# A change to a kernel

A Trainium2 kernel in Tile. Each change is traced through the code before it is run; then its result is given, and at the end why.

## The inputs

From the reference program:

~~~python
D_MODEL = 1024
BATCH = 1
SEQ = 512
DEPTH = 1
GDN_HEADS = 4
GDN_HEAD_DIM = 128
GDN_WIDTH = GDN_HEADS * GDN_HEAD_DIM
GDN_CONV = 4
GDN_CHUNK = 64
S5_GROUP = 16
S5_GROUPS = 32
S5_WIDTH = S5_GROUPS * S5_GROUP
S5_STATE = 64
DIFF_HEADS = 4
DIFF_HEAD_DIM = 64
DIFF_V_DIM = 2 * DIFF_HEAD_DIM
DIFF_WIDTH = DIFF_HEADS * DIFF_V_DIM
Q_BLOCK = 128
MIX_WIDTH = GDN_WIDTH + S5_WIDTH + DIFF_WIDTH
IN_SIZES = (GDN_WIDTH, GDN_WIDTH, GDN_WIDTH, GDN_WIDTH, GDN_HEADS, GDN_HEADS,
            S5_WIDTH,
            DIFF_HEADS * 2 * DIFF_HEAD_DIM, DIFF_HEADS * 2 * DIFF_HEAD_DIM, DIFF_WIDTH)
IN_WIDTH = sum(IN_SIZES)
D_FF = 2816
FFN_CONV = 3
EPS = 1e-6
_first_inputs = first_inputs
_narrow_inputs = first_inputs
DEPTH_2 = 2
D_MIX = 1024
MLA_HEADS = 6
MLA_Q_RANK = 256
MLA_KV_RANK = 128
MLA_NOPE = 64
MLA_ROPE = 32
MLA_V = 64
ROPE_THETA = 10000.0
POOL_WINDOWS = (2, 4, 8, 16)
POOL_GROUP = 64
POOL_WIDTH = POOL_GROUP * len(POOL_WINDOWS)
FOX_HEADS = 6
BLOCK_Q = 128
def setup_inputs(seed=0):
    out = dict(first_inputs(seed))
    for name, value in second_inputs(seed + 1).items():
        if name != "x":
            out[name + "_2"] = value
    return out
def setup_inputs(seed=0):
    import zlib
    import numpy as np
    out = dict(_drawn_inputs(seed))
    spreads = {}
    factors = {'ffn1_norm_2': 8.0,
     'ffn1_w_gu_2': 8.0,
     'ffn1_w_down_2': 8.0,
     'mix_norm_2': 8.0,
     'w_in_2': 8.0,
     'q_a_norm_2': 64.0,
     'w_q_b_2': 8.0,
     'kv_a_norm_2': 64.0,
     'w_kv_b_2': 8.0,
     'pool_w_2': 8.0,
     'pool_scale_2': 8.0,
     'fox_b_f_2': 200.0,
     'w_out_2': 8.0,
     'ffn2_norm_2': 21.374,
     'ffn2_w_gu_2': 8.0,
     'ffn2_w_down_2': 8.0,
     'final_norm_2': 22.764}
    for name, (base, spread) in spreads.items():
        noise = np.random.default_rng([zlib.crc32(name.encode()), seed]).standard_normal(out[name].shape)
        drawn = base * np.exp(spread * noise) if base else spread * noise
        out[name] = __import__('jax').numpy.asarray(drawn.astype(out[name].dtype))
    for name, factor in factors.items():
        out[name] = (out[name] * factor).astype(out[name].dtype)
    return out
~~~

## The kernel

This version passes the check below. Parts that the changes do not touch are left out, as marked.

~~~python
import math
from contextlib import ExitStack
import numpy as np
import concourse.bass as bass
import concourse.tile as tile
from concourse import mybir
F32 = mybir.dt.float32
F32R = mybir.dt.float32r
AF = mybir.ActivationFunctionType
ALU = mybir.AluOpType
PSUM = bass.MemoryType.PSUM
S = 512
# ... lines 13 to 17 left out
BIG = 1e30
# ... lines 19 to 28 left out
class Cols:
    def __init__(self):
        self.parts, self.at, self.n = [], {}, 0
    def add(self, name, a):
        a = np.asarray(a, np.float32)
        self.at[name] = (self.n, a.shape[1])
        self.parts.append(a)
        self.n += a.shape[1]
    def array(self):
        return np.ascontiguousarray(np.concatenate(self.parts, axis=1))
def by_feature(v):
    return v.reshape(-1, 128).T
def constants():
    i = np.arange(128)
    a = Cols()
    a.add("ident", np.eye(128))
    causal = np.zeros((128, 512))
    causal[:, 384:] = np.where(i[None, :] <= i[:, None], 0.0, -BIG)
    a.add("causal", causal)
    small = np.ones((128, 3))
    small[:, 0] = math.pi / 2
    small[:, 1] = np.where(i < 64, -1.0, 1.0)
    a.add("small", small)
    g = Cols()
# ... lines 53 to 67 stand in the diff
    s.add("chunk", np.broadcast_to(np.arange(64), (128, 64)))
    sel = np.zeros((8, 4, 128), np.float32)
    for n in range(4):
        sel[[n, n + 4], n] = 1.0
    r = Cols()
    inv = np.power(np.float32(10000.0), (-np.arange(0, 32, 2, dtype=np.float32) / np.float32(32)), dtype=np.float64)
    ang = np.arange(S, dtype=np.float32)[None, :] * inv.astype(np.float32)[:, None]
    cos = np.cos(ang.astype(np.float64))
    sin = np.sin(ang.astype(np.float64))
    one = np.ones((64, S))
    cc = np.concatenate([cos, cos])
    ss = np.concatenate([-sin, sin])
    r.add("rq", np.concatenate([cc, ss, one]))
# ... lines 81 to 88 stand in the diff
    invw = np.zeros((128, 2))
    for q in range(4):
        rows = slice(64 * (q % 2), 64 * (q % 2) + 64)
        cnt[rows, 16 * (q // 2):16 * (q // 2) + 16] = (np.float32(1) / np.minimum(t + 1, WINDOWS[q]).astype(np.float32))
        invw[rows, q // 2] = 1.0 / WINDOWS[q]
    r.add("cnt", cnt)
    r.add("invw", invw)
    selA = np.zeros((128, 6))
    selB = np.zeros((128, 6))
    for h in range(6):
        selA[96 + h, h] = 8.0
# ... lines 100 to 106 stand in the diff
    def units(w):
        k, n = w.shape
        return np.ascontiguousarray(w.reshape(k // 128, 128, n // 128, 128).transpose(2, 1, 0, 3))
    def up_units(w):
        u = units(w)
        return np.ascontiguousarray(np.stack([u[:22], u[22:]], axis=1).reshape(44, 128, 8, 128))
    A["x"] = I["x"][0]
    w = I["w_in"][0]
    zero = np.zeros((D, 120), w.dtype)
    cols = []
    for h in range(4):
        for base in (2568, 3080, 3592):
            cols.append(w[:, base + 128 * h:base + 128 * h + 128])
    for q in range(4):
        cols.append(w[:, 2056 + 128 * q:2056 + 128 * q + 128])
    cols.append(np.concatenate([w[:, 2048:2056], zero], axis=1))
    for h in range(4):
        for base in (0, 512, 1024, 1536):
# ... lines 125 to 131 stand in the diff
        A[name + "_up"] = up_units(up)
        A[name + "_d0"] = units(down[:HALF[0] * 128])
        A[name + "_d1"] = units(down[HALF[0] * 128:])
    ffn("f0", I["ffn_w_up"][0], I["ffn_w_down"][0])
    for l in range(2):
        ffn(f"f1{l}", I["ffn1_w_gu_2"][l], I["ffn1_w_down_2"][l])
        ffn(f"f2{l}", I["ffn2_w_gu_2"][l], I["ffn2_w_down_2"][l])
        w = I["w_in_2"][l]
        z58 = np.zeros((D, 26), w.dtype)
        kr = w[:, 384:416]
        f = w[:, 1824:1830]
        mixed = np.concatenate([kr, kr, f, z58, f, z58], axis=1)
        A[f"w_in2{l}"] = units(np.concatenate(
# ... lines 145 to 148 left out
        A[f"w_qb{l}"] = units(np.concatenate([rope, swap, nope], axis=2).reshape(256, 768))
# ... lines 150 to 153 left out
        A[f"wo_mla{l}"] = units(wo2[0:384])
        A[f"wo_pool{l}"] = units(wo2[384:640])
        A[f"wo_fox{l}"] = units(wo2[640:1024])
# ... lines 157 to 162 left out
    p = Cols()
# ... lines 164 to 190 left out
        p.add("lam_" + n, rows(I["diff_lambda_" + n][0]))
    A["cols"] = p.array()
    s = Cols()
    two = lambda a, b: np.concatenate([a, b], axis=0)
    flat = lambda a: a.reshape(64, -1)
    bre, bim = (flat(I[n][0].transpose(1, 0, 2)) for n in ("s5_b_re", "s5_b_im"))
    cre, cim = (flat(I[n][0].transpose(2, 0, 1)) for n in ("s5_c_re", "s5_c_im"))
    s.add("P", two(bre, bim))
    s.add("Q", two(bim, bre))
    s.add("R", two(cre, cim))
    s.add("T", two(cim, cre))
    s.add("lre", two(I["s5_lambda_re"][0].T, I["s5_lambda_re"][0].T))
# ... lines 203 to 211 stand in the diff
class Net:
    def __init__(self, ctx, tc, A, at, out):
        self.tc, self.nc, self.A, self.out = tc, tc.nc, A, out
        self.at = at
        pool = lambda name, bufs, **k: ctx.enter_context(tc.tile_pool(name=name, bufs=bufs, **k))
        self.const = pool("const", 1)
        self.xp = pool("xp", 1)
        self.xgp = pool("xgp", 1)
        self.wraw = pool("wraw", 3)
        self.whl = pool("whl", 2)
        self.tmp = pool("tmp", 2)
        self.bc = pool("bc", 1)
        self.cs = pool("cs", 3)
        self.dram = pool("dram", 1, space=bass.MemoryType.DRAM)
        self.xT = [self.x_slot("xT", k) for k in range(KD)]
    def scope(self, es, name, bufs, **k):
        return es.enter_context(self.tc.tile_pool(name=name, bufs=bufs, reuse_waits="tile", **k))
    def psum(self, es, pp, ps, po):
        self.pp = self.scope(es, "pp", pp, space=PSUM)
        self.pm = self.scope(es, "pm", ps, space=PSUM)
        self.pa = self.scope(es, "pa", po, space=PSUM) if po else None
    def x_slot(self, name, k):
        return self.xp.tile([128, S], F32, name=f"{name}{k}", tag=f"xT{k}")
    def consts(self, pool, key):
        n = self.at[key].n
        t = pool.tile([128, n], F32, name=key, tag=key)
        self.nc.gpsimd.dma_start(out=t, in_=self.A[key])
        return {k: t[:, o:o + w] for k, (o, w) in self.at[key].at.items()}
    def ps(self):
        return self.pm.tile([128, S], F32, name="ps", tag="ps")
# ... lines 242 to 247 left out
    def ts(self, out, a, s1, op0, s2=None, op1=None, eng=None):
        kw = {} if op1 is None else dict(op1=op1)
        (eng or self.nc.vector).tensor_scalar(out=out, in0=a, scalar1=s1, scalar2=s2, op0=op0, **kw)
    def stt(self, out, a, s, b, op0, op1):
        self.nc.vector.scalar_tensor_tensor(out=out, in0=a, scalar=s, in1=b, op0=op0, op1=op1)
    def act(self, out, a, func, **kw):
        self.nc.scalar.activation(out=out, in_=a, func=func, **kw)
    def split_of(self, pool, src, name, scale=None, bufs=None):
        h = pool.tile([128, S], F32R, name=name + "h", tag=name + "h", bufs=bufs)
        l = pool.tile([128, S], F32R, name=name + "l", tag=name + "l", bufs=bufs)
        self.split_into(h, l, src, scale)
        return h, l
    def split_into(self, h, l, src, scale=None):
# ... lines 261 to 263 left out
        else:
            self.act(h, src, AF.Copy, scale=scale)
            self.stt(l, src, scale, h.bitcast(F32), ALU.mult, ALU.subtract)
    def weights(self, src, kt):
        n = kt * 128
        raw = self.wraw.tile([128, 8 * 128], F32, name="wr", tag="wr")
        self.nc.sync.dma_start(out=raw[:, :n], in_=src.rearrange("p k n -> p (k n)"))
        h = self.whl.tile([128, 8 * 128], F32R, name="wh", tag="wh")
# ... lines 272 to 287 left out
    def weave(self, parts, until=lambda: False):
        now = 0.0
        live = [[0.0, p[0], n, p[1], p[2] if len(p) > 2 else None] for n, p in enumerate(parts)]
        while live and not until():
            ok = [f for f in live if f[4] is None or f[4]()]
            assert ok, "parts wait for each other"
            due = [f for f in ok if f[0] <= now]
            f = min(due, key=lambda f: (f[1], f[2])) if due else min(ok, key=lambda f: (f[0], f[1], f[2]))
            now = max(now, f[0])
            try:
                r = next(f[3])
            except StopIteration:
                live.remove(f)
                continue
            if callable(r):
                f[0], f[4] = now, r
            else:
                now += r[0]
                f[0], f[4] = now + r[1], None
        return [(f[1], f[3], f[4]) for f in live]
# ... lines 308 to 313 left out
    def take(self, slots, n=1):
# ... lines 315 to 318 left out
    def rstd_steps(self, tiles, scale, eps, pool=None, tag="rstd", bufs=None):
# ... lines 320 to 323 left out
        v = self.c4("cv")
# ... lines 325 to 327 left out
        yield from self.spread(p, r)
        out = (pool or self.bc).tile([128, S], F32, name=tag, tag=tag, bufs=bufs)
# ... lines 330 to 332 left out
    def c4(self, tag, shape=(128, 4), dt=F32):
        return self.cs.tile(list(shape), dt, name=tag, tag=tag)
    def squares(self, tiles, eng=None):
        acc = None
        for t in tiles:
            t, scale = t if isinstance(t, tuple) else (t, 1.0)
            sq = self.tmp.tile([128, S], F32, name="sq", tag="sq")
            self.act(sq, t, AF.Square, scale=scale)
            if acc is None:
                acc = sq
            else:
                new = self.tmp.tile([128, S], F32, name="acc", tag="acc")
                self.tt(new, acc, sq, ALU.add, eng=eng or self.nc.gpsimd)
                acc = new
# ... lines 347 to 351 left out
    def rsqrt(self, v):
        M = ALU.mult
        g, r, t = self.c4("cg", dt=mybir.dt.int32), self.c4("cr"), self.c4("ct")
        self.ts(g, v.bitcast(mybir.dt.int32), -0.5, M, 1597463007.0, ALU.add)
        cur = g.bitcast(F32)
        for _ in range(3):
            self.tt(t, cur, cur, M)
            self.stt(t, t, -0.5, v, M, M)
            self.stt(r, t, 1.5, cur, ALU.add, M)
            cur = r
        return r
    def spread(self, p, r):
# ... lines 364 to 370 left out
        for n in range(4):
            self.mm(p[:, n * 128:n * 128 + 128], self.sel[:, n], rT)
# ... lines 373 to 380 left out
    def add_product(self, src, xs, scale=None):
        self.at_once(self.add_steps(src, xs, scale))
    def add_steps(self, src, xs, scale=None):
        for o in range(KD):
            p = self.product(src[o], xs)
            if scale is None:
                self.tt(self.xT[o], p, self.xT[o], ALU.add)
            else:
                self.stt(self.xT[o], p, scale, self.xT[o], ALU.mult, ALU.add)
            yield 0.65 * len(xs), 0
    def transposed(self, blocks, rows=128):
        p = self.ps()
        for n, b in enumerate(blocks):
            self.nc.tensor.transpose(p[:, n * 128:n * 128 + rows], b, self.ident[:rows, :rows])
        return p
    def run(self):
        nc = self.nc
        c = self.consts(self.const, "cst_a")
# ... lines 399 to 404 stand in the diff
            self.ffn(f"f1{l}", self.col[f"ffn1_norm{l}"], scale=0.5, before=None if l else self.col["final"])
            self.second_mixing(l)
            self.ffn(f"f2{l}", self.col[f"ffn2_norm{l}"], scale=0.5, last=(l == 1))
    def ffn(self, name, gain, scale=None, conv=False, before=None, last=False):
        A, nc = self.A, self.nc
        with ExitStack() as es:
            self.psum(es, 5, 3, 0)
            gp, fp = self.scope(es, "gp", 14), self.scope(es, "fp", 2)
            if before is None:
                xs = self.gained(gain)
                r = self.rstd(self.xT, 1.0 / D, EPS)
# ... lines 416 to 420 left out
            if last:
                self.fin = self.scope(es, "fin", 1)
            i = 0
            for half in range(2):
                gs = []
                for _ in range(HALF[half]):
# ... lines 427 to 440 left out
                    gs.append(self.split_of(gp, g, "gs"))
                    i += 1
                if last and half == 1:
                    self.finish(self.add_steps(A[f"{name}_d{half}"], gs, scale), fp)
                else:
                    self.add_product(A[f"{name}_d{half}"], gs, scale)
    def two_norms(self, gain):
        M = ALU.mult
        p, v = self.ps(), self.c4("cv")
# ... lines 450 to 454 left out
        p, v = self.ps(), self.c4("cv")
        self.sums(p, [acc2])
        self.stt(v, p[:, 0:4], 1.0 / D, r1, M, M)
# ... lines 458 to 467 left out
        for k in range(KD):
            self.stt(self.xT[k], self.xT[k], gain[:, k:k + 1], out[1], M, M)
        return out[0]
    def finish(self, steps, fp):
        nc, M = self.nc, ALU.mult
        ot = self.fin.tile([128, 4, D], F32, name="ot")
        acc, sq = None, None
        for k, _ in enumerate(steps):
            sq = self.tmp.tile([128, S], F32, name="sq", tag="sq")
            self.act(sq, self.xT[k], AF.Square)
            if k < KD - 1:
                if acc is not None:
                    new = self.tmp.tile([128, S], F32, name="acc", tag="acc")
                    self.tt(new, acc, sq, ALU.add, eng=nc.gpsimd)
                    sq = new
                acc = sq
# ... lines 484 to 487 left out
        p, v = self.ps(), self.c4("cv")
        self.sums(p, [acc, sq])
# ... lines 490 to 497 left out
    def conv3(self, fp, p, r, i, tag):
        taps = self.col["ffn_conv"][:, 3 * i:3 * i + 3]
        pad = fp.tile([128, S + 2], F32, name="pad" + tag, tag="pad" + tag)
        self.nc.gpsimd.memset(pad[:, 0:2], 0.0)
        self.tt(pad[:, 2:], p, r, ALU.mult)
        c = fp.tile([128, S], F32, name="cv" + tag, tag="cv" + tag)
        self.act(c, pad[:, 2:], AF.Identity, scale=taps[:, 2:3], bias=self.col["ffn_conv_b"][:, i:i + 1])
        self.stt(c, pad[:, 1:S + 1], taps[:, 1:2], c, ALU.mult, ALU.add)
        self.stt(c, pad[:, 0:S], taps[:, 0:1], c, ALU.mult, ALU.add)
        return c
    def softmax(self, ap, small, p, n, scale):
        e = ap.tile([128, S], F32, name="e", tag="e", bufs=self.n_e)
# ... lines 510 to 516 left out
    def attend(self, ap, small, room, qT, kT, vtok, scale, po, rows):
        yield from self.take(room, 4)
        es = []
        for qb in range(4):
# ... lines 521 to 527 left out
            es.append(e)
            yield 0.21 * (qb + 1), 0
        for qb in range(4):
            yield from self.pv(ap, es[qb], qb, vtok, po[rows, qb * 128:qb * 128 + 128])
            room.n += 1
    def pv(self, ap, a, qb, vtok, out):
        n = (qb + 1) * 128
        pt = self.transposed([a[:, kb * 128:kb * 128 + 128] for kb in range(qb + 1)])
        at = ap.tile([128, S], F32, name="at", tag="at", bufs=2)
        self.nc.scalar.copy(out=at[:, :n], in_=pt[:, :n])
        yield 0.06 * (qb + 1), 0.8
        for kb in range(qb + 1):
            self.mm(out, vtok(kb), at[:, kb * 128:kb * 128 + 128], start=(kb == 0), stop=(kb == qb))
        yield 0.21 * (qb + 1), 0
# ... lines 542 to 548 stand in the diff
                dp, small = self.scope(es, "dfp", 1), self.scope(es, "dfs", 8)
                sp = self.scope(es, "s5p", 1)
                self.first_load(sp)
                away = [self.dram.tile([128, S], F32, name=f"xd{k}", tag=f"xd{k}") for k in range(KD)]
                for k in range(KD):
                    self.nc.sync.dma_start(out=away[k], in_=self.xT[k])
                with self.tc.tile_pool(name="s5r", bufs=1, reuse_waits="tile") as pr:
# ... lines 556 to 571 stand in the diff
        nc.gpsimd.dma_start(out=sel, in_=self.A["sel"])
        self.sel = self.const.tile([8, 4, 128], F32R, name="selr")
        nc.gpsimd.tensor_copy(out=self.sel, in_=sel)
        blocks = []
        for n in range(4):
            src = self.A["x"][n * 128:n * 128 + 128]
            if n < 3:
                t = self.wraw.tile([128, D], F32, name="wr", tag="wr")
                nc.sync.dma_start(out=t, in_=src)
                blocks.append([t[:, :S], t[:, S:]])
            else:
                t = [sp.tile([128, S], F32, name=f"su{i}", tag=f"su{i}") for i in range(2)]
# ... lines 584 to 586 left out
        ps = [f() for f in (self.ps, self.ps, self.ps, self.ps, self.po, self.po)]
        ps += [self.pp.tile([128, S], F32, name="pp", tag="pp") for _ in range(2)]
        v2, v = self.c4("v2", (128, 4, 2)), self.c4("cv")
        self.xs = [tuple(self.xgp.tile([128, S], F32R, name=f"xg{c}{k}", tag=f"xg{c}{k}") for c in "hl")
                   for k in range(KD)]
        for n in range(4):
            for i in range(2):
                sq = self.tmp.tile([128, S], F32, name="acc", tag="acc")
                self.act(sq, blocks[n][i], AF.Square, accum_out=v2[:, n, i:i + 1])
# ... lines 596 to 598 left out
            if n % 2:
                c = slice(n * 128 - 128, n * 128 + 128)
                for k in range(KD):
                    (h, l), g = self.xs[k], gain[:, k:k + 1]
                    self.act(h[:, c], ps[k][:, c], AF.Copy, scale=g)
                    nc.vector.tensor_copy(out=self.xT[k][:, c], in_=ps[k][:, c])
                    self.stt(l[:, c], self.xT[k][:, c], g, h[:, c].bitcast(F32), ALU.mult, ALU.subtract)
        self.tt(v, v2[:, :, 0], v2[:, :, 1], ALU.add)
        self.ts(v, v, 1.0 / D, ALU.mult, EPS, ALU.add)
        p = self.ps()
        self.at_once(self.spread(p, self.rsqrt(v)))
        self.r = self.bc.tile([128, S], F32, name="rstd", tag="rstd")
# ... lines 611 to 619 stand in the diff
        t = pool.tile([128, S], F32, name=tag, tag=tag, bufs=bufs)
        self.tt(t, p, self.r, ALU.mult)
        return t
    def diff_lambda(self, small):
        nc = self.nc
        lam = small.tile([128, 8], F32, name="lam", tag="lam", bufs=1)
        junk = small.tile([128, 64], F32, name="junk", tag="junk", bufs=1)
        for n, (a, b) in enumerate((("q1", "k1"), ("q2", "k2"))):
            nc.vector.tensor_tensor_reduce(out=junk, in0=self.col["lam_" + a], in1=self.col["lam_" + b],
                                           op0=ALU.mult, op1=ALU.add, scale=1.0, scalar=0.0, accum_out=lam[:, n:n + 1])
        self.act(lam[:, 2:4], lam[:, 0:2], AF.Exp)
        self.tt(lam[:, 4:5], lam[:, 3:4], lam[:, 2:3], ALU.subtract)
        self.ts(lam[:, 5:6], lam[:, 4:5], -LAM_INIT, ALU.add)
        return lam[:, 5:6]
    def diff(self, dp, small, lane, nlam, outs):
        nc = self.nc
        for h in (lane, lane + 2):
            slot = lambda name, k: self.x_slot(name, 4 * lane + k)
            ts = []
            for c, name in enumerate(("dq", "dk", "dv")):
                ts.append(slot(name, c))
                self.tt(ts[-1], self.proj(3 * h + c), self.r, ALU.mult)
# ... lines 642 to 644 left out
            vt = slot("dvt", 3).rearrange("p (n v) -> p n v", n=4)
            nc.scalar.copy(out=vt, in_=pv.rearrange("p (n v) -> p n v", n=4))
            yield 0.25, 0
            po = self.po()
            for qb in range(4):
                n = (qb + 1) * 128
                es = []
                for c in range(2):
# ... lines 653 to 655 left out
                    es.append(self.softmax(dp, small, p, n, 0.125))
                rs = small.tile([128, 2], F32, name="rs", tag="rs")
                nc.vector.reciprocal(out=rs[:, 0:1], in_=es[0][1])
                nc.vector.reciprocal(out=rs[:, 1:2], in_=es[1][1])
                self.tt(rs[:, 1:2], rs[:, 1:2], nlam, ALU.mult)
                a = es[0][0]
                self.ts(a[:, :n], a[:, :n], rs[:, 0:1], ALU.mult)
                self.stt(a[:, :n], es[1][0][:, :n], rs[:, 1:2], a[:, :n], ALU.mult, ALU.add)
                yield 0.42 * (qb + 1), 3.0
                yield from self.pv(dp, a, qb, lambda kb: vt[:, kb, :], po[:, qb * 128:n])
            oT = slot("do", 2)
            nc.scalar.copy(out=oT, in_=po)
            rr = yield from self.rstd_steps([oT], 1.0 / 128, EPS, tag=f"rstd{2 + lane}")
            self.stt(oT, oT, self.col["diff_norm"], rr, ALU.mult, ALU.mult)
            self.ts(oT, oT, 1.0 - LAM_INIT, ALU.mult)
            outs.append((h, self.split_of(self.op, oT, "g")))
    def reduced(self, pool, x, shape, tag):
# ... lines 673 to 675 left out
        for c in (TWO_PI_A, TWO_PI_B, TWO_PI_C):
            self.stt(x, n, -c, x, ALU.mult, ALU.add)
        self.ts(x, x, PI_CAP, ALU.min, -PI_CAP, ALU.max)
    def exp_exact(self, pool, x, shape, tag):
# ... lines 680 to 682 left out
        M, A = ALU.mult, ALU.add
# ... lines 684 to 687 left out
        for c in (LN2_A, LN2_B):
            self.stt(x, n, -c, x, M, A)
        self.ts(p, x, 1.0 / 5040.0, M)
        for d in (720.0, 120.0, 24.0, 6.0, 2.0, 1.0):
            self.stt(p, p, 1.0 / d, x, A, M)
        self.stt(x, p, 1.0, e.bitcast(F32), A, M)
    def sincos(self, pool, x, shape, tag):
        sn = pool.tile(shape, F32, name=tag + "s", tag=tag + "s")
        cs = pool.tile(shape, F32, name=tag + "c", tag=tag + "c")
        self.act(sn, x, AF.Sin)
        self.stt(cs, x, -1.0, x, ALU.mult, ALU.max)
        self.act(cs, cs, AF.Sin, scale=-1.0, bias=self.halfpi)
        return sn, cs
    def s5_tables(self, sp, pr):
        nc = self.nc
        M = ALU.mult
        K = self.consts(sp, "cst_s")
        P = self.consts(pr, "s5")
# ... lines 706 to 717 left out
        mult = K["mult"].unsqueeze(2).to_broadcast(sh)
# ... lines 719 to 721 left out
        sn, cs = self.sincos(pr, fl(ang), [128, 512], "an")
        self.tt(mag, a.unsqueeze(1).to_broadcast(sh), mult, M)
        self.exp_exact(pr, fl(mag), [128, 512], "an")
        pre = sp.tile(sh, F32, name="pre", tag="pre")
        pim = sp.tile(sh, F32, name="pim", tag="pim")
        v3 = lambda t: t.rearrange("p (a b) -> p a b", a=16)
        self.tt(pre, mag, v3(cs), M)
        self.tt(pim, mag, v3(sn), M)
        th8 = sp.tile([128, 2, 32], F32, name="th8", tag="th8")
# ... lines 731 to 733 left out
        c1 = v3(cs)[:, 6, :]
# ... lines 735 to 744 left out
        self.stt(nr, sh2, -2.0, nr, M, ALU.add)
# ... lines 746 to 759 left out
        t512 = lambda tag, pool=sp: pool.tile([128, 32, 16], F32, name=tag, tag=tag)
# ... lines 761 to 776 left out
        return K, th8, pre, pim, B1, B2, C1, C2
    def s5(self, sp, sq, tables, outs):
        nc = self.nc
        M = ALU.mult
        K, th8, pre, pim, B1, B2, C1, C2 = tables
        uts, ys = [], []
        for i in range(4):
            uts.append(self.scaled(sp, self.proj(12 + i), f"su{i}"))
            yield 5.2, 0
        pool = nc.gpsimd
        for i in range(4):
# ... lines 788 to 792 left out
            t4 = lambda tag, bufs=1: sq.tile(sh4, F32, name=tag, tag=tag, bufs=bufs)
            def cmul(tag, j0, m1, m2, eng, bufs=1):
                w, t = t4(tag, bufs), t4("w4t")
# ... lines 796 to 800 left out
            W = cmul("W", 8, C1, C2, pool)
# ... lines 802 to 804 left out
            KT = sq.tile([128, 8, 128], F32, name="KT", tag="KT")
            for q in range(2):
# ... lines 807 to 810 left out
                self.tt(KT[:, 4 * q:4 * q + 4, :], p.rearrange("p (j c) -> p j c", j=4),
                        K["bd16"].unsqueeze(1).to_broadcast([128, 4, 128]), M)
            self.stt(KT[:, 7, :], self.ident, self.col["s5_d"][:, i:i + 1], KT[:, 7, :], M, ALU.add)
            WT = sq.tile([128, 8, 128], F32, name="WT", tag="WT")
# ... lines 815 to 819 left out
            ut = sq.tile([64, 8, 8, 16], F32, name="ut", tag="w4j")
# ... lines 821 to 831 left out
            U = sq.tile([128, 8, 64], F32, name="U", tag="z0")
            nc.scalar.copy(out=U, in_=p.rearrange("p (g c) -> p g c", g=8))
            shc = [128, 8, 64]
            ca = sq.tile([128, 512], F32, name="ca", tag="ca")
            v8 = lambda t: t.rearrange("p (g c) -> p g c", g=8)
            self.tt(v8(ca), th8[:, 0, G].unsqueeze(2).to_broadcast(shc),
                    K["chunk"].unsqueeze(1).to_broadcast(shc), M)
            self.reduced(sq, ca, [128, 512], "ca")
            sn, cs = self.sincos(sq, ca, [128, 512], "ca")
            rho = sq.tile([128, 512], F32, name="rho", tag="rho")
# ... lines 842 to 848 left out
            z0 = sq.tile([128, 512], F32, name="z0", tag="z0")
            z1 = sq.tile([128, 512], F32, name="z1", tag="can")
            self.tt(z0, X, cs, M)
            self.tt(z1[lo], X[hi], sn[hi], M)
            self.stt(z1[hi], X[lo], -1.0, sn[lo], M, M)
            self.tt(z0, z0, z1, ALU.add)
            z = sq.tile([128, 512], F32, name="z", tag="ca")
            nc.vector.tensor_tensor_scan(out=z, data0=rho, data1=z0, initial=0.0, op0=M, op1=ALU.add)
            zc = sq.tile([128, 8, 64], F32, name="zc", tag="z0")
            zs = sq.tile([128, 8, 64], F32, name="zs", tag="rho")
# ... lines 859 to 861 left out
            self.tt(zc[:, :, 1:64], m63(z, every), m63(cs, every), M)
            self.tt(zs[hi, :, 1:64], m63(z, lo), m63(sn, lo), M)
            self.stt(zs[lo, :, 1:64], m63(z, hi), -1.0, m63(sn, hi), M, M)
            self.tt(zc[:, :, 1:64], zc[:, :, 1:64], zs[:, :, 1:64], ALU.add)
# ... lines 866 to 876 left out
            yt = sq.tile([128, 8, 4, 16], F32, name="yt", tag="can")
# ... lines 878 to 884 left out
            y1 = sp.tile([128, S], F32, name=f"y1{i}", tag=f"su{i}")
# ... lines 886 to 889 left out
        for o in range(4):
            p = self.product(self.A["w_glu"][o], [y[1] for y in ys])
            sg = sq.tile([128, S], F32, name="sgl", tag="cas")
            self.act(sg, p, AF.Sigmoid, bias=self.col["s5_b_glu"][:, o:o + 1])
            y1 = ys[o][0]
            self.tt(y1, y1, sg, M)
            y2s.append(y1)
            yield 2.6, 0
        rr = yield from self.rstd_steps(y2s, 1.0 / 512, EPS, tag="rstd2")
        for o in range(4):
            t = sq.tile([128, S], F32, name="s5o", tag="cac")
            self.stt(t, y2s[o], self.col["s5_norm"][:, o:o + 1], rr, M, M)
            outs.append((o, self.split_of(self.op, t, "o")))
# ... lines 903 to 911 stand in the diff
        for n in range(4):
            nc.tensor.transpose(pt[:, 8 * n:8 * n + 8], ab[:, n * 128:n * 128 + 128], self.ident[0:8, 0:8])
        t44 = lambda tag: gc.tile([128, 4, 4], F32, name=tag, tag=tag)
        at = gc.tile([128, 4, 8], F32, name="abt", tag="abt")
        nc.vector.tensor_copy(out=at, in_=pt[:, 0:32].rearrange("p (n c) -> p n c", n=4))
        beta, x, e, g = t44("beta"), t44("gx"), t44("ge"), t44("gg")
        self.act(beta, at[:, :, 0:4], AF.Exp, scale=-1.0)
        self.ts(beta, beta, 1.0, ALU.add)
        nc.vector.reciprocal(out=beta, in_=beta)
        rowc = lambda t: t.unsqueeze(1).to_broadcast([128, 4, 4])
        self.tt(x, at[:, :, 4:8], rowc(self.col["dt_bias"]), ALU.add)
        self.stt(e, x, -1.0, x, M, ALU.max)
# ... lines 924 to 934 left out
        self.stt(g, x, 0.0, l, ALU.max, ALU.add)
        ea = gc.tile([128, 4], F32, name="ea", tag="ea")
# ... lines 937 to 940 left out
        f = lambda t: t.rearrange("p n h -> p (n h)")
        pc = self.ps()
        self.mm(pc[:, 0:16], K["triu"], f(g))
        self.mm(pc[:, 16:32], K["blk"], f(g))
        gcs, gl = t44("gcs"), t44("gl")
        nc.vector.tensor_copy(out=f(gcs), in_=pc[:, 0:16])
        self.tt(f(gl), pc[:, 16:32], f(gcs), ALU.subtract)
        kd, be = t44("kd"), t44("be")
        self.act(kd, gl, AF.Exp)
        self.act(be, gcs, AF.Exp)
        self.tt(be, be, beta, M)
# ... lines 952 to 965 stand in the diff
        for c in range(3):
# ... lines 967 to 976 stand in the diff
            o = gp.tile([128, S], F32, name=f"g{c}", tag=f"g{c}")
            self.act(o, cv, AF.Silu)
            qkv.append(o)
# ... lines 980 to 995 stand in the diff
        yield 0.25, 0
        rk = yield from self.rstd_steps([k], 1.0, EPS, tag="rstd3")
# ... lines 998 to 1004 stand in the diff
        for n in range(4):
            c = slice(n * 128, n * 128 + 128)
            self.mm(kk[:, c], k[:, c], k[:, c])
        for n in range(4):
            self.stt(L[:, n], kk[:, n * 128:n * 128 + 128], beta[:, n, h:h + 1], L[:, n], M, M)
        for n in range(4):
            c = slice(n * 128, n * 128 + 128)
# ... lines 1012 to 1018 stand in the diff
        vb = t3("vb")
        self.tt(vb, n4(pv), bcn(beta, h), M)
        first.n += 1
        yield 2.2, 1.0
        X, T = t3("X"), t3("T")
        pl = self.transposed([L[:, n] for n in range(4)])
        self.tt(X, n4(pl), cn(K["m1"]), M)
        self.tt(X, cn(self.ident), X, ALU.subtract)
        self.tt(T, L, cn(K["m1l"]), M)
        self.tt(T, cn(self.ident), T, ALU.subtract)
        yield 0.25, 1.5
        for b in (2, 4, 8, 16, 32):
            half = lambda t: t.rearrange("p n (a two b) -> p n a two b", two=2, b=b)[:, :, :, 1, :]
            half1 = lambda t: t.rearrange("p (a two b) -> p a two b", two=2, b=b)[:, :, 1, :]
# ... lines 1033 to 1039 stand in the diff
            for n in range(4):
                self.mm(px[:, n * 64:n * 64 + 64], T[:, n], Y[:, n])
            self.tt(half(X), half(X), px[:, 0:256].rearrange("p (n a b) -> p n a b", n=4, b=b), ALU.subtract)
            yield 0.45, 0.8
            if b < 32:
                T = t3("T")
                pt = self.transposed([X[:, n] for n in range(4)])
                nc.scalar.copy(out=T, in_=n4(pt))
                yield 0.25, 0
        yield from self.take(third)
# ... lines 1050 to 1060 stand in the diff
        po = self.po()
        St = None
        for n in range(8):
            rows, c = slice(64 * (n % 2), 64 * (n % 2) + 64), slice(64 * n, 64 * n + 64)
            tn = n // 2
            if St is None:
                vn = u[rows, tn]
# ... lines 1068 to 1074 stand in the diff
                yield 0.35, 0.5
# ... lines 1076 to 1082 stand in the diff
                    self.stt(new, St, EG[:, 64 * n + 63:64 * n + 64], pS[:, 0:128], M, ALU.add)
# ... lines 1084 to 1094 stand in the diff
        self.stt(oT, oT, self.col["gdn_norm"], rr, M, M)
        self.tt(oT, oT, zs, M)
        outs.append((h, self.split_of(self.op, oT, "g")))
    def second_mixing(self, l):
        nc, A = self.nc, self.A
        with ExitStack() as es:
            self.psum(es, 2, 4, 2)
            self.op = self.scope(es, "op2", 7)
            cp, mp, hp, small = (self.scope(es, n, b) for n, b in (("mxc", 1), ("mxp", 1), ("mxh", 2), ("mxs", 8)))
            self.K = self.consts(cp, "cst_r")
            self.plw = mp.tile([128, 2, 128], F32, name="plw", tag="plw")
            nc.gpsimd.dma_start(out=self.plw, in_=A[f"pool_w{l}"])
# ... lines 1107 to 1111 left out
            room, lane = Slots(8), Slots(2)
# ... lines 1113 to 1117 left out
            parts += [(20, self.out_after((ob,), 2, f"wo_pool{l}")), (21, self.out_after((oa,), 3, f"wo_mla{l}")),
                      (22, self.out_after((oc,), 3, f"wo_fox{l}"))]
            self.weave(parts)
    def prelude(self, mp, l):
        nc, K, W, xs = self.nc, self.K, self.W, self.xs
        M = ALU.mult
# ... lines 1124 to 1126 left out
        for i in range(2):
            qa.append(self.scaled(mp, self.product(W[i], xs), f"a{i}"))
            yield 5.2, 0
        kva = self.scaled(mp, self.product(W[2], xs), "a2")
        yield 5.2, 0
        rqa = yield from self.rstd_steps(qa, 1.0 / 256, EPS, tag="rstd2")
        rt = t1("rt", "rt")
        self.tt(rt, rqa, K["rq"], M)
        qas = [self.split_of(self.op, qa[i], "o", self.col[f"q_a_norm{l}"][:, i:i + 1]) for i in range(2)]
        rkv = yield from self.rstd_steps([kva], 1.0 / 128, EPS, tag="rstd3")
        kvs = self.split_of(self.op, kva, "o", self.col[f"kv_a_norm{l}"])
        mixed = self.scaled(mp, self.product(W[3], xs), "a3")
        yield 5.2, 1.0
        psw = self.ps()
        self.mm(psw, K["perm"], mixed)
        kpe, tk = t1("kpe", "kpe"), t1("tk", "a0")
        self.tt(tk[lo], psw[lo], K["sin"][lo], M)
        self.tt(kpe[lo], mixed[lo], K["cos"][lo], M)
# ... lines 1145 to 1149 left out
        self.stt(ax[hi], lf[hi], -1.0, lf[hi], M, ALU.max)
        self.act(ax[hi], ax[hi], AF.Exp, scale=-1.0)
        self.act(ax[hi], ax[hi], AF.Ln, bias=1.0)
        self.stt(lf[hi], lf[hi], 0.0, ax[hi], ALU.min, ALU.subtract)
# ... lines 1154 to 1160 left out
    def mla(self, hp, small, room, lane, pair, l, outs):
        nc, A = self.nc, self.A
        M = ALU.mult
        lo, hi = slice(0, 64), slice(64, 128)
        yield lambda: self.latent is not None
        yield from self.take(lane)
        qas, kvs, kpe, rt, rkv = self.latent
        po = None
        for c in range(2):
# ... lines 1170 to 1176 left out
            vT = hp.tile([64, S], F32, name="vT", tag="vT", bufs=1)
# ... lines 1178 to 1184 left out
            vt = hp.tile([128, 4, 64], F32, name="vt", tag="vt")
            nc.scalar.copy(out=vt, in_=pv[:, 0:256].rearrange("p (n v) -> p n v", n=4))
            yield 0.25, 0
            po = po or self.po()
            yield from self.attend(hp, small, room, qf, kf, lambda kb: vt[:, kb, :], 1.0 / math.sqrt(96.0), po,
                                   (lo, hi)[c])
        outs.append((pair, self.split_of(self.op, po, "o")))
        lane.n += 1
    def fox(self, hp, small, room, lane, pair, outs):
        nc, W, xs, r, K = self.nc, self.W, self.xs, self.r, self.K
        M = ALU.mult
        lo, hi = slice(0, 64), slice(64, 128)
        yield lambda: self.forget is not None
        yield from self.take(lane)
# ... lines 1199 to 1201 left out
        for c in range(2):
# ... lines 1203 to 1205 left out
            nc.gpsimd.tensor_scalar(out=qf[hi], in0=cum[hi], scalar1=K["selA"][hi, h:h + 1],
                                    scalar2=K["selB"][hi, h:h + 1], op0=M, op1=ALU.add)
# ... lines 1208 to 1216 left out
        vT = self.scaled(hp, self.product(W[10 + pair], xs), "fv", bufs=1)
        yield 5.2, 0.8
        pv = self.transposed([vT[:, n * 128:n * 128 + 128] for n in range(4)])
        vt = hp.tile([128, 4, 128], F32, name="fvt", tag="fvt", bufs=1)
        nc.scalar.copy(out=vt, in_=pv.rearrange("p (n v) -> p n v", n=4))
        yield 0.25, 0
        po = self.po()
        for c in range(2):
            src = (lo, hi)[c]
            yield from self.attend(hp, small, room, qfs[c], kfs[c], lambda kb: vt[:, kb, src], 0.125, po, src)
        outs.append((pair, self.split_of(self.op, po, "o")))
        lane.n += 1
    def pooled(self, hp, mp, l, outs):
        nc, K, r = self.nc, self.K, self.r
        M = ALU.mult
        lo, hi, every = slice(0, 64), slice(64, 128), slice(0, 128)
        for i in range(2):
            p = self.product(self.W[13 + i], self.xs)
            pad = [hp.tile([128, S + 16], F32, name=f"pd{n}", tag=f"pd{n}", bufs=1) for n in range(2)]
            for t in pad:
                nc.gpsimd.memset(t[:, 0:16], 0.0)
            u = self.scaled(mp, p, "pu")
            cur, w = pad[0], 1
            self.act(cur[:, 16:], u, AF.Copy)
            for step in range(2 * i + 2):
                rows = hi if step == 2 * i + 1 else every
                nxt = pad[(step + 1) % 2]
# ... lines 1244 to 1249 left out
            for rows, s in ((lo, done), (hi, cur)):
                self.tt(hd[rows], s[rows, 16:32], K["cnt"][rows, 16 * i:16 * i + 16], M)
                self.stt(m[rows], s[rows, 16:], K["invw"][rows, i:i + 1], u[rows], M, ALU.subtract)
# ... lines 1253 to 1258 left out
            outs.append((i, self.split_of(self.op, y, "o")))
            yield 0.85, 0
def build(nc, A, at, upto=None):
    with tile.TileContext(nc) as tc:
        with ExitStack() as ctx:
            aps = {k: nc.dram_tensor(f"in_{k}_dram", a.shape, mybir.dt.from_np(a.dtype), kind="ExternalInput").ap()
                   for k, a in A.items()}
            out = nc.dram_tensor("out_0_dram", (1, S, D), F32, kind="ExternalOutput").ap()
            Net(ctx, tc, aps, at, out).run()
def kernel(**inputs):
    import concourse.bacc as bacc
    from concourse.bass_utils import run_bass_kernel_spmd
    A, at = lay_out(inputs)
    nc = bacc.Bacc("TRN2", target_bir_lowering=False, num_devices=1)
    build(nc, A, at)
    arrays = {f"in_{k}_dram": a for k, a in A.items()}
    r = run_bass_kernel_spmd(nc, [arrays], core_ids=[0])
    return r.results[0]["out_0_dram"]
~~~

## The check

Each version is built for the chip and then run in the instruction-level simulator with its race detector on. The run must end, and the outputs must be finite and agree with the reference within bounds. A version can fail by a data race, a semaphore race, a deadlock, NaN or inf, wrong values, a read of memory that it has not written, or a refusal by the build. The simulator fills memory that was never written with NaN and refuses most reads of bytes that still belong to an earlier tile. Tile gives a tile its slot at its first write; tiles of one tag take their slots in the order in which the code first writes them, while other ready work may be reordered; a deadlock over slots is found when the kernel is built.

## Change 1, to the kernel above

~~~diff
--- before.py
+++ after.py
@@ -53,15 +53,16 @@
     same = (i[:, None] // 64) == (i[None, :] // 64)
     g.add("triu", same & (i[:, None] <= i[None, :]))
     g.add("blk", same)
-    g.add("MA", np.where(same & (i[:, None] <= i[None, :]), 0.0, -BIG))
-    g.add("ML", np.where(same & (i[:, None] > i[None, :]), 0.0, BIG))
+    m = Cols()
+    m.add("MA", np.where(same & (i[:, None] <= i[None, :]), 0.0, -BIG))
+    m.add("ML", np.where(same & (i[:, None] > i[None, :]), 0.0, BIG))
     for b in (1, 2, 4, 8, 16, 32):
         sb = (i[:, None] // (2 * b)) == (i[None, :] // (2 * b))
         first = (i // b) % 2 == 0
-        m = sb & first[:, None] & ~first[None, :]
-        g.add(f"m{b}", m if b == 1 else m[:, ~first])
+        mb = sb & first[:, None] & ~first[None, :]
+        m.add(f"m{b}", mb if b == 1 else mb[:, ~first])
     sb = (i[:, None] // 2) == (i[None, :] // 2)
-    g.add("m1l", sb & (i[:, None] > i[None, :]))
+    m.add("m1l", sb & (i[:, None] > i[None, :]))
     s = Cols()
     s.add("bd16", (i[:, None] // 16) == (i[None, :] // 16))
     s.add("mult", np.broadcast_to(np.concatenate([7 - np.arange(8), 1 + np.arange(8)]), (128, 16)))
@@ -81,8 +82,8 @@
     r.add("cos", np.concatenate([cc, cc, one]))
     r.add("sin", np.concatenate([ss, ss, one]))
     perm = np.zeros((128, 128))
-    for m in range(64):
-        perm[(m // 32) * 32 + (m % 32 + 16) % 32, m] = 1.0
+    for c in range(64):
+        perm[(c // 32) * 32 + (c % 32 + 16) % 32, c] = 1.0
     r.add("perm", perm)
     t = np.arange(16)
     cnt = np.zeros((128, 32))
@@ -100,7 +101,7 @@
         selB[64 + h, h] = -8.0
     r.add("selA", selA)
     r.add("selB", selB)
-    return a, g, s, r, sel
+    return a, g, m, s, r, sel
 def lay_out(inputs):
     I = {k: np.asarray(v) for k, v in inputs.items()}
     A = {}
@@ -125,7 +126,7 @@
             cols.append(w[:, base + 128 * h:base + 128 * h + 128])
     A["w_in"] = units(np.concatenate(cols, axis=1))
     wo = I["w_out"][0]
-    A["wo_gdn"] = units(wo[0:512])
+    A["wo_g0"], A["wo_g1"] = units(wo[0:256]), units(wo[256:512])
     A["wo_ds"] = units(np.concatenate([wo[1024:1536], wo[512:1024]], axis=0))
     A["w_glu"] = units(I["s5_w_glu"][0])
     def ffn(name, up, down):
@@ -203,9 +204,11 @@
     s.add("lim", two(I["s5_lambda_im"][0].T, I["s5_lambda_im"][0].T))
     s.add("ldt", rows(I["s5_log_dt"][0]))
     A["s5"] = s.array()
-    ca, cg, cs, cr, A["sel"] = constants()
-    A["cst_a"], A["cst_g"], A["cst_s"], A["cst_r"] = (c.array() for c in (ca, cg, cs, cr))
-    return A, dict(cols=p, s5=s, cst_a=ca, cst_g=cg, cst_s=cs, cst_r=cr)
+    *csts, A["sel"] = constants()
+    csts = dict(zip(("cst_a", "cst_g", "cst_m", "cst_s", "cst_r"), csts))
+    for k, c in csts.items():
+        A[k] = c.array()
+    return A, dict(cols=p, s5=s, **csts)
 class Slots:
     def __init__(self, n):
         self.n = n
@@ -399,6 +402,7 @@
         self.ident, self.causal = c["ident"], c["causal"]
         self.halfpi, self.sgn, self.one = (c["small"][:, n:n + 1] for n in range(3))
         self.col = self.consts(self.const, "cols")
+        self.added = set()
         self.first_mixing()
         self.ffn("f0", self.col["ffn_norm"], conv=True)
         for l in range(2):
@@ -542,7 +546,7 @@
     def first_mixing(self):
         with ExitStack() as outer:
             self.psum(outer, 2, 3, 3)
-            self.op = self.scope(outer, "op", 4)
+            self.op, gc = self.scope(outer, "op", 4), self.scope(outer, "gdg", 1)
             od, os5, og = [], [], []
             self.gate_done, self.n_e = False, 6
             with ExitStack() as es:
@@ -556,16 +560,18 @@
                     tables = self.s5_tables(sp, pr)
                 sq = self.scope(es, "s5q", 1)
                 nlam = self.diff_lambda(small)
-                self.weave([(0, self.s5(sp, sq, tables, os5))]
+                self.weave([(0, self.s5(sp, sq, tables, os5)), (5, self.gates(gc))]
                            + [(10 + n, self.diff(dp, small, n, nlam, od)) for n in range(2)])
             self.xT = [self.x_slot("xT", k) for k in range(KD)]
             for k in range(KD):
                 self.nc.sync.dma_start(out=self.xT[k], in_=away[k])
             with ExitStack() as es:
-                gc, gp = self.scope(es, "gdc", 1), self.scope(es, "gdp", 1)
-                locks = [Slots(1) for _ in range(3)]
-                self.weave([(0, self.gates(gc))] + [(1 + h, self.gdn(gp, h, locks, os5, og)) for h in range(4)]
-                           + [(20, self.out_after((od, os5), 8, "wo_ds")), (21, self.out_after((og,), 4, "wo_gdn"))])
+                gp = self.scope(es, "gdp", 2)
+                K = self.consts(self.scope(es, "gdc", 1), "cst_m")
+                locks = [Slots(n) for n in (2, 2, 1)]
+                self.weave([(1 + h, self.gdn(gp, K, h, locks, og)) for h in range(4)]
+                           + [(20, self.out_after((od, os5), 8, "wo_ds"))]
+                           + [(21 + n, self.out_after((og,), 2, f"wo_g{n}")) for n in range(2)])
     def first_load(self, sp):
         nc, gain = self.nc, self.col["attn_norm"]
         sel = self.tmp.tile([8, 4, 128], F32, name="sel", tag="sq")
@@ -611,9 +617,11 @@
         nc.scalar.copy(out=self.r, in_=p)
     def out_after(self, outs, n, w):
         yield lambda: sum(len(o) for o in outs) >= n
-        yield from self.add_steps(self.A[w], [t for o in outs for _, t in sorted(o, key=lambda e: e[0])])
+        todo = [t for o in outs for _, t in sorted(o, key=lambda e: e[0])[:n]]
         for o in outs:
-            o.clear()
+            del o[:n]
+        yield from self.add_steps(self.A[w], todo)
+        self.added.add(w)
     def proj(self, unit):
         return self.product(self.A["w_in"][unit], self.xs)
     def scaled(self, pool, p, tag, bufs=None):
@@ -903,9 +911,9 @@
     def gates(self, gc):
         nc = self.nc
         M = ALU.mult
-        self.gk = K = self.consts(gc, "cst_g")
+        K = self.consts(gc, "cst_g")
         p = self.proj(16)
-        ab = gc.tile([8, S], F32, name="ab", tag="ab")
+        ab = self.tmp.tile([8, S], F32, name="ab", tag="sq")
         self.tt(ab, p[0:8], self.r[0:8], M)
         yield 5.2, 1.0
         pt = self.ps()
@@ -952,14 +960,14 @@
         self.gate = beta, g, gcs, kd, be
         self.gate_done = True
         yield 0.2, 1.0
-    def gdn(self, gp, h, locks, held, outs):
+    def gdn(self, gp, K, h, locks, outs):
         nc = self.nc
         M = ALU.mult
         first, second, third = locks
         bcn = lambda t, h: t[:, :, h].unsqueeze(2).to_broadcast([128, 4, 128])
         cn = lambda t: t.unsqueeze(1).to_broadcast([128, 4, t.shape[-1]])
         n4 = lambda t: t.rearrange("p (n s) -> p n s", n=4)
-        t3 = lambda tag, bufs=1: gp.tile([128, 4, 128], F32, name=tag, tag=tag, bufs=bufs)
+        t3 = lambda tag, bufs=None: gp.tile([128, 4, 128], F32, name=tag, tag=tag, bufs=bufs)
         fl = lambda t: t.rearrange("p n s -> p (n s)")
         yield from self.take(first)
         qkv = []
@@ -967,10 +975,10 @@
             p = self.proj(17 + 4 * h + c)
             i = 4 * c + h
             taps = self.col["gdn_conv"][:, 4 * i:4 * i + 4]
-            pad = gp.tile([128, S + 3], F32, name="gpad", tag="gpad", bufs=2)
+            pad = gp.tile([128, S + 3], F32, name="gpad", tag="gpad")
             nc.gpsimd.memset(pad[:, 0:3], 0.0)
             self.tt(pad[:, 3:], p, self.r, M)
-            cv = gp.tile([128, S], F32, name="gcv", tag="gcv", bufs=2)
+            cv = gp.tile([128, S], F32, name="gcv", tag="gcv")
             self.act(cv, pad[:, 3:], AF.Copy, scale=taps[:, 3:4])
             for t in (2, 1, 0):
                 self.stt(cv, pad[:, t:t + S], taps[:, t:t + 1], cv, M, ALU.add)
@@ -980,16 +988,15 @@
             yield 5.2, 0
         q, k, v = qkv
         yield lambda: self.gate_done
-        K = self.gk
         beta, g, gcs, kd, be = self.gate
         G = self.ps()
         yield from self.spread(G, gcs[:, :, h])
-        at, L = t3("attn", 2), t3("L")
+        at, L = t3("attn"), t3("L")
         for n in range(4):
             c = slice(n * 128, n * 128 + 128)
             self.stt(at[:, n], G[:, c], gcs[:, n, h:h + 1], K["MA"], ALU.subtract, ALU.add)
             self.stt(L[:, n], G[:, c], gcs[:, n, h:h + 1], K["ML"], ALU.subtract, ALU.add)
-        EG = gp.tile([128, S], F32, name="EG", tag="EG", bufs=2)
+        EG = gp.tile([128, S], F32, name="EG", tag="EG")
         self.act(EG, G, AF.Exp)
         self.act(at, at, AF.Exp)
         self.act(L, L, AF.Exp, scale=-1.0)
@@ -998,7 +1005,7 @@
         self.tt(k, k, rk, M)
         rq = yield from self.rstd_steps([q], 128.0, 128.0 * EPS, tag="rstd3")
         self.tt(q, q, rq, M)
-        qd = gp.tile([128, S], F32, name="qd", tag="qd", bufs=2)
+        qd = gp.tile([128, S], F32, name="qd", tag="qd")
         self.tt(qd, q, EG, M)
         yield from self.take(second)
         kk, kq = self.ps(), self.ps()
@@ -1012,7 +1019,7 @@
             self.mm(kq[:, c], k[:, c], q[:, c])
         self.tt(at, n4(kq), at, M)
         pk = self.transposed([k[:, n * 128:n * 128 + 128] for n in range(4)])
-        kbe, kdd = t3("kbe"), t3("kdd", 2)
+        kbe, kdd = t3("kbe"), t3("kdd")
         self.tt(kbe, n4(pk), bcn(be, h), M)
         self.tt(kdd, n4(pk), bcn(kd, h), M)
         pv = self.transposed([v[:, n * 128:n * 128 + 128] for n in range(4)])
@@ -1033,7 +1040,7 @@
             py = self.ps()
             for n in range(4):
                 self.mm(py[:, n * 64:n * 64 + 64], L[:, n], half1(X[:, n]))
-            Y = gp.tile([128, 4, 64], F32, name="Y", tag="Y", bufs=2)
+            Y = gp.tile([128, 4, 64], F32, name="Y", tag="Y")
             self.tt(Y, n4(py[:, 0:256]), cn(K[f"m{b}"]), M)
             yield 0.45, 0.8
             px = self.ps()
@@ -1050,11 +1057,11 @@
         pu, pw = self.ps(), self.ps()
         for n in range(4):
             self.mm(pu[:, n * 128:n * 128 + 128], X[:, n], vb[:, n])
-        u = t3("u")
+        u = t3("u", 1)
         nc.scalar.copy(out=u, in_=n4(pu))
         for n in range(4):
             self.mm(pw[:, n * 128:n * 128 + 128], kbe[:, n], X[:, n])
-        wT = gp.tile([128, S], F32, name="wT", tag="wT")
+        wT = gp.tile([128, S], F32, name="wT", tag="wT", bufs=1)
         nc.scalar.copy(out=wT, in_=pw)
         second.n += 1
         yield 1.7, 0.8
@@ -1068,7 +1075,7 @@
             else:
                 pw = self.ps()
                 self.mm(pw[rows, 0:128], wT[:, c], St)
-                vt = gp.tile([128, 128], F32, name="vn", tag="vn", bufs=2)
+                vt = gp.tile([128, 128], F32, name="vn", tag="vn")
                 vn = vt[rows]
                 self.tt(vn, u[rows, tn], pw[rows, 0:128], ALU.subtract)
                 self.mm(po[:, c], St, qd[:, c], stop=False)
@@ -1076,7 +1083,7 @@
             if n < 7:
                 pS = self.ps()
                 self.mm(pS[:, 0:128], kdd[rows, tn], vn)
-                new = gp.tile([128, 128], F32, name="St", tag="St", bufs=2)
+                new = gp.tile([128, 128], F32, name="St", tag="St")
                 if St is None:
                     nc.vector.tensor_copy(out=new, in_=pS[:, 0:128])
                 else:
@@ -1084,11 +1091,11 @@
             self.mm(po[:, c], vn, at[rows, tn, 64 * (n % 2):64 * (n % 2) + 64], start=(St is None))
             St = new
             yield 0.35, 0.5
-        yield lambda: not held
+        yield lambda: "wo_ds" in self.added
         third.n += 1
-        oT = gp.tile([128, S], F32, name="goT", tag="goT")
+        oT = gp.tile([128, S], F32, name="goT", tag="goT", bufs=1)
         nc.scalar.copy(out=oT, in_=po)
-        zs = self.scaled(gp, self.proj(17 + 4 * h + 3), "gcv", bufs=2)
+        zs = self.scaled(gp, self.proj(17 + 4 * h + 3), "gcv")
         self.act(zs, zs, AF.Silu)
         yield 5.2, 0
         rr = yield from self.rstd_steps([oT], 1.0 / 128, EPS, tag="rstd2")
~~~

### Trace

1. The hunks in order.
 - `constants`: MA, ML, `m{b}` and m1l move from `g` to a new Cols `m`. The local mask becomes `mb`, the `perm` loop variable becomes `c`, and the return gains `m`.
 - `lay_out`: `wo_gdn` is split into `wo_g0` and `wo_g1`, and the constants are zipped under five names.
 - `run`: `self.added`.
 - `first_mixing`: pool `gdg` (1) in the outer scope; `gates` joins the first weave; `gdp` goes from 1 to 2 bufs; `gdc` holds cst_m; locks become 2, 2, 1; there are three output parts.
 - `out_after`: slices, deletes before adding, and records the name.
 - `gates`: local K; `ab` moves to `tmp` tag "sq".
 - `gdn`: K is a parameter. Default bufs become 2, so g0..g2, L, kbe, vb, X and T double. attn, kdd, EG, qd, gpad, gcv, Y, vn and St stay at 2; u, wT and goT stay at 1. The wait becomes `"wo_ds" in self.added`.

2. Names and shapes. `return a, g, m, s, r, sel` has six entries; the starred unpack takes five, matching the five keys. `gates` reads `K["triu"]` and `K["blk"]`, both left in `g`. `gdn` reads MA, ML, m1, m1l and m2..m32, all in `m`. Renaming the perm loop keeps `m` a Cols. `wo[0:256]` gives units of two k-blocks, and two heads give two activations. Closed.

3. Is `gate` written before use? The first weave returns only when its parts are exhausted, so `self.gate` is set. Its tiles are in `gdg`, opened on `outer` before `es`, so they outlive the inner scope. Closed.

4. Can `ab` in tag "sq" (2 slots) block? It is held from the `self.tt(ab, ...)` write to the four transposes. A `squares` over four tiles in that window would need both slots, and its sums would come before `pt` in tag "ps". `gates` has priority 5 and yields 5.2, 1.0. The only four-tile squares in this weave is at the end of `s5`, after the four-trip loop. A clash needs `gates` to start that late, and several of the s5 yields are left out. Possible, not shown.

5. `out_after` on `og`: at two entries both parts see `>= 2`, but priority 21 is taken first and deletes before its first yield, so 22 sees an empty list. `sorted(...)[:2]` and `del o[:2]` agree if heads finish as 0, 1, 2, 3. The third lock is single and lower heads have priority, so that order holds on the printed priorities. Closed. The op tag "g" has four slots, filled by diff; gdn outputs wait for `self.added.add(w)`, after every wo_ds product is emitted. Closed.

6. Space in the second phase, in KiB: g0..g2 6; gpad about 2; gcv, attn, L, EG, qd, kbe, kdd, vb, X and T 20; Y, vn and St 2. That is about 30, doubled to about 60, plus 6 single and 3.25 for cst_m, so roughly 70. The printed permanent pools and `op` come to about 130 with unseen columns. The total is near 200 against about 208 KiB usable in the Trainium skill's SBUF page, but it cannot be formed exactly. No finding.

7. Locks against slots. How many heads can hold attn? It is written under `first` and last read in `self.mm(po[:, c], vn, at[rows, tn, ...])` at n=7 under `third`. `first` is released after `vb`; `second` is released after u and wT, once `third` is held. With locks 2, 2, 1, head 0 can be in `third`, head 1 in `second` and heads 2 and 3 in `first`. That is four heads on two attn slots. EG, qd and kdd also live until the recurrence ends.

8. Does waiting for attn merely delay? Head 2 starts when head 0 reaches `first.n += 1`. It writes G(2) in "ps", which has three slots by `self.psum(outer, 2, 3, 3)`. Then `self.stt(at[:, n], G[:, c], ...)` needs the third attn tile. attn(0) and attn(1) fill the slots, so the write waits for the end of head 0's recurrence, and G(2) keeps a ps slot. One held slot alone leaves two for head 0's py and px, so this is not yet a cycle.

9. What comes next on head 2? `take(second)`. Before, `second` held one head, and head 1 kept it until it got `third`, after head 0's recurrence had been emitted. Now head 0 does `second.n += 1; yield 1.7, 0.8` before its recurrence, and the count of 2 lets head 2 in while head 1 still holds the other. Head 2 then emits `kk, kq = self.ps(), self.ps()`, followed by pk. kk(2) drains once L(0) is free, after the solve. kq(2) is read by `self.tt(at, n4(kq), at, M)`, which needs attn(2): held. pk(2) is read by `self.tt(kdd, n4(pk), bcn(kd, h), M)`, whose slot waits for kdd(0), read by `self.mm(pS[:, 0:128], kdd[rows, tn], vn)` until n=6: held.

10. Count the ps slots: G(2), kq(2), pk(2) make three of three. Head 0's later `pw = self.ps()` and `pS = self.ps()` come after them in tag order, so they get no slot. Without them head 0 does not reach n=7, so attn(0) and kdd(0) are never released. The cycle is closed if head 2's step is emitted before head 0's recurrence is.

11. Is it emitted that early? `weave` fills each latency of head 0 with the next due part. The solve has five trips with gaps of 0.8, so about a dozen gaps. Head 1 uses 0.45 of a gap and head 2 gets the rest. Head 2 needs three projections, one spread and two `rstd_steps`, roughly a dozen steps. The recurrence then gives about fifteen more gaps of 0.5 (`yield 0.35, 0.5`), and head 1 soon waits on `third`. So head 2 very likely enters its second stage before trip n=7 is emitted.

12. Head 3 makes it tighter. It enters `first` when head 1 leaves it, and its G(3) waits for attn(1), which is released only after head 1's recurrence. G(2) and G(3) then take two slots, and kq(2) the last. The exact counts depend on left-out lines of `rstd_steps` and `spread`, but two independent routes lead to the same full tag.

13. Remaining places: vn and St have 2 slots but are used only under the single `third`. po has 3 banks with one head in the recurrence and one awaiting its copy. u and wT, at one slot, are written after `take(third)`. These close.

14. Weighing: names, data and output order hold. The fault met first is the circular slot wait of steps 9 to 12: three ps banks held by a head waiting for attn and kdd tiles of an earlier head that itself needs a ps bank. A deadlock found at build is forecast; the weave's exact interleaving and the space total are the uncertainties.

Verdict before the run: it deadlocks (chance of passing: 20 in 100).

### Result

The version deadlocked.

~~~text
DeadlockException: Deadlock detected!
Tile attn_3394 (needed by I-3396, InstTensorScalarPtr from kernel.py::255) is waiting for a slot of tag 'attn' (without tag= or offset=, a tile's tag is its name) of pool 'gdp' (bufs=2); all of that tag's slots are held by attn_2645, attn_2818.
Tile wh_4546 (needed by I-4548, InstActivation from kernel.py::257) is waiting for a slot of tag 'wh' (without tag= or offset=, a tile's tag is its name) of pool 'whl' (bufs=2); all of that tag's slots are held by wh_4508, wh_4527.
Tile wr_4601 (needed by I-4602, InstDMACopy from kernel.py::273) is waiting for a slot of tag 'wr' (without tag= or offset=, a tile's tag is its name) of pool 'wraw' (bufs=3); all of that tag's slots are held by wr_4544, wr_4563, wr_4582.
Tile ps_3868 (needed by I-3877, InstMatmult from kernel.py::248) is waiting for a slot of tag 'ps' (without tag= or offset=, a tile's tag is its name) of pool 'pm' (bufs=3); all of that tag's slots are held by ps_3325, ps_3551, ps_3867.
If the tiles on a line above must be live at the same time, raise bufs= for their tag or give some of them another tag.
  line 1280, in kernel: build(nc, A, at)
  line 1269, in build: with tile.TileContext(nc) as tc:
~~~

## Trying a fix

Steps 7 to 10 found this fault: attn_3394 waits behind attn_2645 and attn_2818 in two slots, while ps_3868 waits behind ps_3325, ps_3551 and ps_3867. The locks 2, 2, 1 admit too many heads. A repair must count a head until its recurrence ends.

~~~diff
--- before.py
+++ after.py
@@ -569,5 +569,5 @@
                 gp = self.scope(es, "gdp", 2)
                 K = self.consts(self.scope(es, "gdc", 1), "cst_m")
-                locks = [Slots(n) for n in (2, 2, 1)]
+                locks = [Slots(n) for n in (2, 2, 2, 1)]
                 self.weave([(1 + h, self.gdn(gp, K, h, locks, og)) for h in range(4)]
                            + [(20, self.out_after((od, os5), 8, "wo_ds"))]
@@ -964,5 +964,5 @@
         nc = self.nc
         M = ALU.mult
-        first, second, third = locks
+        first, live, second, third = locks
         bcn = lambda t, h: t[:, :, h].unsqueeze(2).to_broadcast([128, 4, 128])
         cn = lambda t: t.unsqueeze(1).to_broadcast([128, 4, t.shape[-1]])
@@ -989,4 +989,5 @@
         q, k, v = qkv
         yield lambda: self.gate_done
+        yield from self.take(live)
         beta, g, gcs, kd, be = self.gate
         G = self.ps()
@@ -1094,4 +1095,5 @@
         yield lambda: "wo_ds" in self.added
         third.n += 1
+        live.n += 1
         oT = gp.tile([128, S], F32, name="goT", tag="goT", bufs=1)
         nc.scalar.copy(out=oT, in_=po)
~~~

With `live` at 2, no third head emits G, attn, EG, qd or kdd before an earlier head's recurrence has been emitted, so no ps bank waits on a later one. Both solves still overlap, and projections may run ahead. No tile is added, so space stays as it was. The lock order cannot cycle. The risk left is a hidden wait in the left-out lines of `rstd_steps` and `spread`, or a head overtaking another in output order. Chance of passing: 84 in 100.

The patched version passed the check.

The pass confirms that bounding heads by `live` lets the ordering finish; the patched version was not run on a chip. The patch cures the cycle for the check but gives up an overlap: a third head's G and q and k norms now wait for `wo_ds` and an earlier recurrence. With `live` at 2, `second` never blocks. "Steps 7 to 10 found this fault" holds for the cycle, not for step 10's three ps tiles. "A repair must count a head until its recurrence ends" is too strict: the message itself names more slots for the tag as another way.

## Why change 1 failed

Tiles of one tag are served in code order, so a head that waits for a slot while it keeps a "ps" slot that the heads holding it still need may be emitted only after the last reads that free that slot. attn, EG, qd and kdd have two slots and live into the recurrence, past the release of `first`. Before the change `second` admitted one head and was released only under `third`, so a waiting third head kept no more than its G.

On a chip. The build stops while the instructions are being ordered, so no program exists and nothing reaches a chip.

The trace in hindsight. The forecast of a deadlock was right. Steps 7 and 8 decided it, with step 9's point that `second` now admits head 2: lock counts against tile lifetimes, and G held in "ps" by a head without an attn slot.

Step 10's named trio, G(2), kq(2), pk(2), is false. No yield stands between the making of kq and pk, so their numbers would lie close together, but the three held tiles are hundreds apart. The numbering instead fits a kk holding the last slot and its kq waiting: four products and four `stt` come between, and I-3877 is then the first product into kq. Step 9's kk that drains, and step 12's kq in the last slot, do not fit that either. The part of ps_3551 is not shown, nor why that kk did not drain, so step 14's three banks held by one head are not shown either. The cycle itself stands.

Steps 11 and 12 rested on left-out lines of `rstd_steps` and `spread` and on estimated gaps; the first run settles that the interleaving occurs. The patched version adds no tile and leaves `ab` alone, so its pass answers the space doubt of step 6, and step 4's clash did not occur in its order.

To carry over. When a change lets more coroutines past a lock, count for each tile that outlives the lock how many heads can hold it at once, and compare with its bufs; then check whether the waiting head keeps a slot of another tag, in PSUM or in SBUF, that the holders still need.
